# Re-partitioning the SBUF page pool of the attention phases: a separate two-slot pool, fewer general pages, and a new placement and load order for the reloaded Winograd operands

A Trainium2 kernel in Tile, reviewed for correctness before it was run.

## The reference

~~~python
import math
import jax, jax.numpy as jnp
from jax import lax
import numpy as np
D_MODEL = 1024
BATCH = 1
SEQ = 1024
DEPTH = 1
N_MEM = 256
MAX_POS_OFFSET = 1024
BLOCK = 128
RMS_EPS = 1e-6
NEG_INF = -1e30
MLA_HEADS = 8
MLA_NOPE = 64
MLA_ROPE = 32
MLA_V = 64
MLA_QK_DIM = MLA_NOPE + MLA_ROPE
MLA_Q_RANK = 384
MLA_KV_RANK = 256
ROPE_THETA = 10000.0
MLA_WIDTH = MLA_HEADS * MLA_V
DIL_PAIRS = ((128, 1), (512, 4), (2048, 16))
DIL_GROUPS = 3
DIL_HEADS_PER_GROUP = 4
DIL_HEADS = DIL_GROUPS * DIL_HEADS_PER_GROUP
DIL_HEAD_DIM = 128
DIL_WIDTH = DIL_HEADS_PER_GROUP * DIL_HEAD_DIM
MEM_HEADS = 4
MEM_HEAD_DIM = 128
MEM_WIDTH = MEM_HEADS * MEM_HEAD_DIM
N_BRANCH = 3
D_FF = 2816
CONV_WIDTH = 3
OFF_Q = MLA_Q_RANK
OFF_KV = OFF_Q + MLA_KV_RANK
OFF_KR = OFF_KV + MLA_ROPE
OFF_DIL = OFF_KR + 3 * DIL_HEADS * DIL_HEAD_DIM
OFF_MEMQ = OFF_DIL + MEM_WIDTH
D_IN = OFF_MEMQ + N_BRANCH * D_MODEL
kernel_name = "hybrid_mla_dilated_memory_convffn"
def _rms_norm(x, g):
    xf = x.astype(jnp.float32)
    y = xf * lax.rsqrt(jnp.mean(xf * xf, axis=-1, keepdims=True) + RMS_EPS)
    return (y * g.astype(jnp.float32)).astype(x.dtype)
def _rope(t, positions):
    half = t.shape[-1] // 2
    inv_freq = ROPE_THETA ** (-jnp.arange(half, dtype=jnp.float32) / half)
    ang = positions.astype(jnp.float32)[:, :, None, None] * inv_freq
    cos, sin = jnp.cos(ang), jnp.sin(ang)
    t1 = t[..., :half].astype(jnp.float32)
    t2 = t[..., half:].astype(jnp.float32)
    return jnp.concatenate([t1 * cos - t2 * sin, t2 * cos + t1 * sin], axis=-1).astype(t.dtype)
def _alibi_slopes(n):
    return jnp.exp2(-8.0 * jnp.arange(1, n + 1, dtype=jnp.float32) / n)
def _mla(c_q, c_kv, k_rope, positions, q_norm, w_uq, kv_norm, w_ukv):
    B, S, _ = c_q.shape
    q = (_rms_norm(c_q, q_norm) @ w_uq).reshape(B, S, MLA_HEADS, MLA_QK_DIM)
    q = jnp.concatenate([q[..., :MLA_NOPE], _rope(q[..., MLA_NOPE:], positions)], axis=-1)
    kv = (_rms_norm(c_kv, kv_norm) @ w_ukv).reshape(B, S, MLA_HEADS, MLA_NOPE + MLA_V)
    k_pe = jnp.broadcast_to(_rope(k_rope[:, :, None, :], positions), (B, S, MLA_HEADS, MLA_ROPE))
    k = jnp.concatenate([kv[..., :MLA_NOPE], k_pe], axis=-1)
    v = kv[..., MLA_NOPE:]
    n_blk = S // BLOCK
    q_blocks = (q * MLA_QK_DIM ** -0.5).reshape(B, n_blk, BLOCK, MLA_HEADS, MLA_QK_DIM).transpose(1, 0, 2, 3, 4)
    key_idx = jnp.arange(S)
    def attend(args):
        q_blk, blk = args
        s = jnp.einsum('bqhd,bkhd->bhqk', q_blk, k).astype(jnp.float32)
        q_idx = blk * BLOCK + jnp.arange(BLOCK)
        s = jnp.where(key_idx[None, :] <= q_idx[:, None], s, NEG_INF)
        p = jax.nn.softmax(s, axis=-1).astype(v.dtype)
        return jnp.einsum('bhqk,bkhd->bqhd', p, v)
    o = lax.map(attend, (q_blocks, jnp.arange(n_blk)))
    return o.transpose(1, 0, 2, 3, 4).reshape(B, S, MLA_WIDTH)
def _dilated_group(q, k, v, window, dilation, slopes):
    B, S, H, dh = q.shape
    span = window // dilation
    L = S // dilation
    n_blk = -(-L // BLOCK)
    Lp = n_blk * BLOCK
    def to_blocks(t):
        t = t.reshape(B, L, dilation, H, dh).transpose(0, 2, 3, 1, 4)
        t = jnp.pad(t, ((0, 0), (0, 0), (0, 0), (0, Lp - L), (0, 0)))
        return t.reshape(B, dilation, H, n_blk, BLOCK, dh)
    def band(t):
        prev = jnp.pad(t, ((0, 0), (0, 0), (0, 0), (1, 0), (0, 0), (0, 0)))[:, :, :, :-1]
        return jnp.concatenate([prev, t], axis=4)
    qb = to_blocks(q) * dh ** -0.5
    kb = band(to_blocks(k))
    vb = band(to_blocks(v))
    s = jnp.einsum('bdhnqe,bdhnke->bdhnqk', qb, kb).astype(jnp.float32)
    dist = jnp.arange(BLOCK)[:, None] + BLOCK - jnp.arange(2 * BLOCK)[None, :]
    key_sub = jnp.arange(n_blk)[:, None, None] * BLOCK - BLOCK + jnp.arange(2 * BLOCK)[None, None, :]
    valid = (dist >= 0) & (dist <= span) & (key_sub >= 0)
    alibi = -slopes.astype(jnp.float32)[:, None, None, None] * (dist * dilation).astype(jnp.float32)
    s = jnp.where(valid, s + alibi, NEG_INF)
    m = jnp.max(s, axis=-1, keepdims=True)
    e = jnp.exp(s - m)
    den = jnp.sum(e, axis=-1, keepdims=True)
    o = jnp.einsum('bdhnqk,bdhnke->bdhnqe', (e / den).astype(v.dtype), vb)
    lse = (m + jnp.log(den))[..., 0]
    o = o.reshape(B, dilation, H, Lp, dh)[:, :, :, :L].transpose(0, 3, 1, 2, 4).reshape(B, S, H, dh)
    lse = lse.reshape(B, dilation, H, Lp)[..., :L].transpose(0, 3, 1, 2).reshape(B, S, H)
    return o, lse
def _dilated_mixture(dil_qkv):
    B, S, _ = dil_qkv.shape
    qkv = dil_qkv.reshape(B, S, 3, DIL_GROUPS, DIL_HEADS_PER_GROUP, DIL_HEAD_DIM)
    slopes = _alibi_slopes(DIL_HEADS).reshape(DIL_HEADS_PER_GROUP, DIL_GROUPS).T
    outs, lses = [], []
    for g, (window, dilation) in enumerate(DIL_PAIRS):
        o, lse = _dilated_group(qkv[:, :, 0, g], qkv[:, :, 1, g], qkv[:, :, 2, g], window, dilation, slopes[g])
        outs.append(o)
        lses.append(lse)
    w = jax.nn.softmax(jnp.stack(lses, axis=0), axis=0)
    o_stack = jnp.stack(outs, axis=0)
    o = jnp.sum(w[..., None].astype(o_stack.dtype) * o_stack, axis=0)
    return o.reshape(B, S, DIL_WIDTH)
def _mem_attention(q, mem, g_mem, w_mem_kv):
    B, S, _ = q.shape
    M = mem.shape[1]
    kv = (_rms_norm(mem, g_mem) @ w_mem_kv).reshape(B, M, 2, MEM_HEADS, MEM_HEAD_DIM)
    qh = q.reshape(B, S, MEM_HEADS, MEM_HEAD_DIM) * MEM_HEAD_DIM ** -0.5
    s = jnp.einsum('bshd,bmhd->bhsm', qh, kv[:, :, 0]).astype(jnp.float32)
    p = jax.nn.softmax(s, axis=-1).astype(q.dtype)
    return jnp.einsum('bhsm,bmhd->bshd', p, kv[:, :, 1]).reshape(B, S, MEM_WIDTH)
def _conv_ffn(h, w_up, conv_w, conv_b, w_down):
    S = h.shape[1]
    u = h @ w_up
    u_pad = jnp.pad(u, ((0, 0), (CONV_WIDTH - 1, 0), (0, 0)))
    z = conv_b + conv_w[0] * u_pad[:, 0:S]
    for j in range(1, CONV_WIDTH):
        z = z + conv_w[j] * u_pad[:, j:j + S]
    gate, val = z[..., :D_FF], z[..., D_FF:]
    return (jax.nn.silu(gate) * val) @ w_down
def _layer(x, mem, positions, g_pre_mix, w_in, b_gate, mla_q_norm, w_uq, mla_kv_norm, w_ukv, g_mem, w_mem_kv,
           w_br_mla, w_br_dil, w_br_mem, w_o, g_post_mix, g_pre_ffn, w_ffn_up, conv_w, conv_b, w_ffn_down, g_post_ffn):
    B, S, _ = x.shape
    h = _rms_norm(x, g_pre_mix)
    proj = h @ w_in
    y_mla = _mla(proj[..., :OFF_Q], proj[..., OFF_Q:OFF_KV], proj[..., OFF_KV:OFF_KR], positions,
                 mla_q_norm, w_uq, mla_kv_norm, w_ukv)
    y_dil = _dilated_mixture(proj[..., OFF_KR:OFF_DIL])
    y_mem = _mem_attention(proj[..., OFF_DIL:OFF_MEMQ], mem, g_mem, w_mem_kv)
    gates = jax.nn.sigmoid((proj[..., OFF_MEMQ:] + b_gate).astype(jnp.float32)).astype(x.dtype)
    gates = gates.reshape(B, S, N_BRANCH, D_MODEL)
    merged = (gates[:, :, 0] * (y_mla @ w_br_mla)
              + gates[:, :, 1] * (y_dil @ w_br_dil)
              + gates[:, :, 2] * (y_mem @ w_br_mem))
    x = x + _rms_norm(merged @ w_o, g_post_mix)
    h2 = _rms_norm(x, g_pre_ffn)
    x = x + _rms_norm(_conv_ffn(h2, w_ffn_up, conv_w, conv_b, w_ffn_down), g_post_ffn)
    return x
def setup_inputs(seed: int = 0) -> dict:
    key = jax.random.key(seed)
    ks = jax.random.split(key, 24)
    f32 = jnp.float32
    def dense(k, fan_in, fan_out):
        return jax.random.normal(k, (DEPTH, fan_in, fan_out), f32) * fan_in ** -0.5
    def gain(k, n):
        return 1.0 + 0.05 * jax.random.normal(k, (DEPTH, n), f32)
    x = jax.random.normal(ks[0], (BATCH, SEQ, D_MODEL), f32)
    mem = jax.random.normal(ks[1], (BATCH, N_MEM, D_MODEL), f32)
    offset = jax.random.randint(ks[2], (BATCH, 1), 0, MAX_POS_OFFSET, dtype=jnp.int32)
    positions = (offset + jnp.arange(SEQ, dtype=jnp.int32)[None, :]).astype(jnp.int32)
    return {
        "x": x,
        "mem": mem,
        "positions": positions,
        "g_pre_mix": gain(ks[3], D_MODEL),
        "w_in": dense(ks[4], D_MODEL, D_IN),
        "b_gate": 0.1 * jax.random.normal(ks[5], (DEPTH, N_BRANCH * D_MODEL), f32),
        "mla_q_norm": gain(ks[6], MLA_Q_RANK),
        "w_uq": dense(ks[7], MLA_Q_RANK, MLA_HEADS * MLA_QK_DIM),
        "mla_kv_norm": gain(ks[8], MLA_KV_RANK),
        "w_ukv": dense(ks[9], MLA_KV_RANK, MLA_HEADS * (MLA_NOPE + MLA_V)),
        "g_mem": gain(ks[10], D_MODEL),
        "w_mem_kv": dense(ks[11], D_MODEL, 2 * MEM_WIDTH),
        "w_br_mla": dense(ks[12], MLA_WIDTH, D_MODEL),
        "w_br_dil": dense(ks[13], DIL_WIDTH, D_MODEL),
        "w_br_mem": dense(ks[14], MEM_WIDTH, D_MODEL),
        "w_o": dense(ks[15], D_MODEL, D_MODEL),
        "g_post_mix": gain(ks[16], D_MODEL),
        "g_pre_ffn": gain(ks[17], D_MODEL),
        "w_ffn_up": dense(ks[18], D_MODEL, 2 * D_FF),
        "conv_w": jax.random.normal(ks[19], (DEPTH, CONV_WIDTH, 2 * D_FF), f32) * CONV_WIDTH ** -0.5,
        "conv_b": 0.01 * jax.random.normal(ks[20], (DEPTH, 2 * D_FF), f32),
        "w_ffn_down": dense(ks[21], D_FF, D_MODEL),
        "g_post_ffn": gain(ks[22], D_MODEL),
    }
def reference(x, mem, positions, g_pre_mix, w_in, b_gate, mla_q_norm, w_uq, mla_kv_norm, w_ukv, g_mem, w_mem_kv,
              w_br_mla, w_br_dil, w_br_mem, w_o, g_post_mix, g_pre_ffn, w_ffn_up, conv_w, conv_b, w_ffn_down,
              g_post_ffn):
    for l in range(DEPTH):
        x = _layer(x, mem, positions, g_pre_mix[l], w_in[l], b_gate[l], mla_q_norm[l], w_uq[l], mla_kv_norm[l],
                   w_ukv[l], g_mem[l], w_mem_kv[l], w_br_mla[l], w_br_dil[l], w_br_mem[l], w_o[l], g_post_mix[l],
                   g_pre_ffn[l], w_ffn_up[l], conv_w[l], conv_b[l], w_ffn_down[l], g_post_ffn[l])
    return x
_drawn_inputs = setup_inputs
def setup_inputs(seed=0):
    import zlib
    import numpy as np
    out = dict(_drawn_inputs(seed))
    spreads = {}
    factors = {'mla_q_norm': 4.069, 'mla_kv_norm': 3.044, 'g_mem': 3.251, 'conv_b': 6.87}
    for name, (base, spread) in spreads.items():
        noise = np.random.default_rng([zlib.crc32(name.encode()), seed]).standard_normal(out[name].shape)
        drawn = base * np.exp(spread * noise) if base else spread * noise
        out[name] = __import__('jax').numpy.asarray(drawn.astype(out[name].dtype))
    for name, factor in factors.items():
        out[name] = (out[name] * factor).astype(out[name].dtype)
    return out
~~~

## The kernel before

This version passed the check below.

Parts that the change does not touch are left out, as marked.

~~~python
import math
from contextlib import ExitStack, contextmanager
import numpy as np
import concourse.bass as bass
import concourse.tile as tile
from concourse import mybir
from concourse._compat import with_exitstack
F32 = mybir.dt.float32
F32R = mybir.dt.float32r
BF16 = mybir.dt.bfloat16
I32 = mybir.dt.int32
AF = mybir.ActivationFunctionType
OP = mybir.AluOpType
AX = mybir.AxisListType
PSUM = bass.MemoryType.PSUM
DRAM = bass.MemoryType.DRAM
P = 128
S = 1024
D = 1024
NB = S // P
KD = D // P
NMEM = 256
EPS = 1e-6
MASKED = -1e30
QR, KVR, ROPE = 384, 256, 32
MLA_H, NOPE, MLA_V = 8, 64, 64
QK = NOPE + ROPE
OFF_DIL = QR + KVR + ROPE
DIL_HG, DH = 4, 128
DILS = (1, 4, 16)
PERM = (1, 4, 8)
SPAN = 128
OFF_MEMQ = OFF_DIL + 3 * 3 * DIL_HG * DH
OFF_GATE = OFF_MEMQ + 512
D_FF = 2816
NF = D_FF // P
MAGIC = 1.5 * 2.0 ** 23
# ... lines 38 to 46 left out
C_N = 1032
def _constants():
# ... lines 49 to 68 left out
    c[:, C_ROPE] = np.tile(np.float32(10000.0) ** (-np.arange(16, dtype=np.float32) / np.float32(16)), 8)
    c[:, C_ONE] = 1.0
    return c
NPG, NWR, NWH, NP, NPT, NRP, NO4 = 13, 4, 4, 3, 4, 5, 8
BRANCHES = ((2, "w_br_mem"), (0, "w_br_mla"), (1, "w_br_dil"))
DIRECT = 3
GATES = [(n, c) for n in (2, 0, 1) for c in range(0, 8, 2)]
class Kern:
    def __init__(self, tc, ctx, ins, out):
        self.tc, self.nc, self.out = tc, tc.nc, out
        self.i = ins
        self.sb = ctx.enter_context(tc.tile_pool(name="sb", bufs=1))
        self.where = {}
        self.dr = ctx.enter_context(tc.tile_pool(name="dr", bufs=1, space=DRAM))
        self.n = 0
    def name(self, s):
        self.n += 1
        return f"{s}_{self.n}"
    def t(self, tag, bufs, shape, dt=F32):
        return self.where.get(tag, self.sb).tile(shape, dt, tag=tag, bufs=bufs, name=self.name(tag))
    def pg(self, shape=(P, 1024), dt=F32):
        return self.t("pg", NPG, list(shape), dt)
    def pp(self, shape=(P, 1024), dt=F32):
        return self.t("p", NP, list(shape), dt)
    def pt(self, shape=(P, 1024), dt=F32R):
        return self.t("pt", NPT, list(shape), dt)
    def arena(self, dt=F32R, shape=(P, 2, 1024), tag="ht"):
        return self.t(tag, {"ht": self.n_ht, "hx": 2, "hT": 5, "hU": 1, "hV": 2}[tag], list(shape), dt)
    def small(self, w=1, h=P):
        return self.t("sm", 24, [P, 16])[:h, :w]
    def junk(self):
        return self.t("y", 2, [P, 1024], BF16)
    def yst(self, shape=(P, 512)):
        return self.t("y", 2, list(shape))
    def ps(self, tag, shape=(P, 512)):
        if tag not in self.banks:
            tag = "f"
        bufs = self.banks[tag]
        return self.psum.tile(list(shape), F32, tag=tag, bufs=bufs, name=self.name(tag))
    def hi(self, out, src, scale=1.0):
# ... lines 109 to 126 left out
    def w_cols(self, w, c0, n=256, k=KD, eng=None, page=False):
        kp = 1024 // n
        his, los = [], []
        for k0 in range(0, k, kp):
            kk = min(kp, k - k0)
            raw = self.pg((P, kk, n)) if page else self.t("wr", NWR, [P, kk, n])
            self.load(raw, w[k0 * P:(k0 + kk) * P, c0:c0 + n].rearrange("(k p) c -> p k c", p=P))
            h = self.t("wh", NWH, [P, kk, n], F32R)
            l = self.t("wl", NWH, [P, kk, n], F32R)
            self.split(h, l, raw, eng=eng if k0 else None)
            his.append(h)
# ... lines 138 to 176 left out
    def consts(self):
        nc = self.nc
        c = self.sb.tile([P, C_N], F32, tag="cst", bufs=1, name="cst")
# ... lines 180 to 186 left out
    def params(self):
# ... lines 188 to 190 left out
        par = self.sb.tile([P, 208], F32, tag="par", bufs=1, name="par")
# ... lines 192 to 210 left out
    def rope_table(self):
        nc = self.nc
        e = nc.vector
        w = self.pg((P, 8, P))
        a, b, n1, c = (w[:, j, :] for j in range(4))
        col = lambda k: self.cst[:, C_ROPE + k:C_ROPE + k + 1]
        pos = self.pg((P, P), I32)
        src = self.i["positions"]
        self.load(pos, bass.AP(tensor=src.tensor, offset=src.offset, ap=[[P, NB], [0, 16], [1, P]]))
# ... lines 220 to 237 left out
        self.tD = self.dr.tile([2, 16, S], F32, name="tD")
# ... lines 239 to 249 left out
    def new_h(self):
        self.hQ = {(x, y): [self.arena(shape=(P, 4, 512), tag="hx" if (x, y) == (0, 1) else "ht") for _ in range(2)]
                   for x in range(2) for y in range(2)}
        self.hT = [lambda k, half, hl=hl: self.hQ[k // 4, half][hl][:, k % 4, :] for hl in range(2)]
    def startup(self):
        nc, i = self.nc, self.i
        gm, gp = self.pg(), self.pg()
        mT = [[self.pt((P, 4, NMEM)) for _ in range(2)] for _ in range(2)]
        xs = [self.pp(), self.pp()]
        ss = self.small(2)
        for b in range(2):
# ... lines 261 to 273 left out
        def loads(b0):
            for b in (b0, b0 + 1):
                xl.append(self.pp() if b in (2, 4) else self.pg())
                self.load(xl[-1], i["x"][b * P:(b + 1) * P, :])
        def norms(b0):
# ... lines 279 to 281 left out
            r = self.rstd(ss, 2, D)
            for a in range(2):
                x = xl[b0 + a]
                if a:
                    nc.scalar.activation(x, x, AF.Copy, scale=r[:, a:a + 1])
                    nc.gpsimd.tensor_tensor(x, x, gp, op=OP.mult)
                else:
                    nc.vector.scalar_tensor_tensor(x, x, r[:, a:a + 1], gp, op0=OP.mult, op1=OP.mult)
        def blocks(b0):
            for q in range(4):
                tp = self.ps("t", (P, 2, 2 * P))
                for k in range(2):
                    for a in range(2):
                        nc.tensor.transpose(tp[:, k, a * P:(a + 1) * P], xl[b0 + a][:, (2 * q + k) * P:(2 * q + k + 1) * P],
                                            self.ident)
                sl = slice(b0 % 4 * P, (b0 % 4 + 2) * P)
                k = slice(2 * (q % 2), 2 * (q % 2) + 2)
                self.split(*[t[:, k, sl] for t in self.hQ[q // 2, b0 // 4]], tp)
        self.mk = [self.pg((P, 4, NMEM), F32R) for _ in range(2)]
        self.mv = [self.pg((P, 2, 512), F32R) for _ in range(2)]
        ws = [self.w_cols(i["w_mem_kv"], 0)]
        loads(0)
        for c in range(4):
            w = ws.pop()
            if c < 3:
                ws.append(self.w_cols(i["w_mem_kv"], 256 * (c + 1), eng=nc.gpsimd))
                loads(2 * c + 2)
            norms(2 * c)
            if c < 2:
                for j in range(2):
                    u = self.ps("u")
                    for k in range(KD):
                        self.mm3(u[:, :NMEM], w(k, j * P, P), [mem(0, k, 0, NMEM), mem(1, k, 0, NMEM)], k == 0, k == KD - 1)
                    h = 2 * c + j
                    self.split(self.mk[0][:, h, :], self.mk[1][:, h, :], u[:, :NMEM])
            else:
                for kt in range(2):
# ... lines 319 to 324 left out
    def spill_h(self):
        self.hD = self.dr.tile([4, P, 4, 512], F32, name="hD")
# ... lines 327 to 329 left out
    def spill_T(self):
        self.tTD = self.dr.tile([8, P, 4, 512], F32, name="tTD")
        B = {q: [[t[:, 2 * j:2 * j + 2, :] for j in range(2)] for t in self.hQ[q]] for q in self.hQ}
        T = self.winograd_rhs(B, lambda n: [[self.pg((P, 2, 512), F32R) for _ in range(2)] for _ in range(2)], True, True)
    def reload_h(self, ahead, pairs):
        T = {n: [None] * 2 for n in range(1, 5)}
        for n in (1, 2, 4, 3):
            for hl in range(2):
                T[n][hl] = self.arena(shape=(P, 4, 512), tag="hV" if n == 1 else "hU" if (n, hl) == (3, 1) else "hT")
        for x in range(2):
            self.hQ[x, 0] = [self.arena(shape=(P, 4, 512)) for _ in range(2)]
        def sums(n, hl):
            return self.load(T[n][hl].bitcast(F32), self.tTD[2 * (n - 1) + hl])
        def quarters(x):
            for hl in range(2):
                for j in range(2):
                    i = self.load(self.hQ[x, 0][hl][:, 2 * j:2 * j + 2].bitcast(F32),
                                  self.hD[2 * x + hl][:, 2 * j:2 * j + 2])
            return i
        for n, hl in ((1, 0), (1, 1), (2, 0), (4, 0), (4, 1), (2, 1)):
            i = sums(n, hl)
        with self.tc.issue_after(i.ins):
            sums(3, 0)
            i = quarters(0)
        with self.tc.issue_after(i.ins):
            raw = [ahead(two) for two in pairs]
        with self.tc.issue_after(self.last_load.ins):
            sums(3, 1)
            quarters(1)
        of = lambda t: [lambda k, hl=hl: t[hl][:, k, :] for hl in range(2)]
        self.B = {"B11": of(self.hQ[0, 0]), "B21": of(self.hQ[1, 0]), "B22": of(self.hQ[1, 1]),
                  **{f"T{n}": of(T[n]) for n in T}}
        return raw
    def pair_scores(self, q, k):
        s = self.ps("s", (P, 2, 256))
        for a in range(2):
            self.mm3(s[:, a, :], [q[0][a], q[1][a]], [k[0][a], k[1][a]], True, True)
        return s
    def mem_branch(self):
        nc, i = self.nc, self.i
        self.yD = self.dr.tile([3, 4, P, S], F32, name="yD")
        ws = [self.w_cols(i["w_in"], OFF_MEMQ + 256 * c) for c in range(2)]
        for c, w in enumerate(ws):
            if c == 1:
                self.spill_T()
            for j in range(2):
                h = 2 * c + j
                q = [self.pg(dt=F32R) for _ in range(2)]
                for half, u in self.feature_unit(w, j * P, self.hT):
                    sl = slice(512 * half, 512 * half + 512)
                    self.split(q[0][:, sl], q[1][:, sl], u, DH ** -0.5)
                for pr in range(4):
                    qs = [[q[hl][:, (2 * pr + a) * P:(2 * pr + a + 1) * P] for a in range(2)] for hl in range(2)]
                    ks = [[self.mk[hl][:, h, :]] * 2 for hl in range(2)]
                    s = self.pair_scores(qs, ks)
                    nm, den, ri = self.small(2), self.small(2), self.small(2)
                    nc.vector.tensor_reduce(nm, s, axis=AX.X, op=OP.max, negate=True)
                    p = self.pp((P, 2, 256))
                    for a in range(2):
                        nc.scalar.activation(p[:, a, :], s[:, a, :], AF.Exp, bias=nm[:, a:a + 1], accum_out=den[:, a:a + 1])
# ... lines 390 to 393 left out
                    for kt in range(2):
                        for a in range(2):
                            nc.tensor.transpose(tp[:, kt, a, :], p[:, a, kt * P:(kt + 1) * P], self.ident)
                    pT = [self.pt((P, 2, 2 * P)) for _ in range(2)]
                    tv = tp.rearrange("p k a q -> p k (a q)")
                    self.split(pT[0], pT[1], tv)
                    if pr % 2 == 0:
                        o = self.ps("o")
                    for kt in range(2):
                        self.mm3(o[:, 256 * (pr % 2):256 * (pr % 2) + 256],
                                 [self.mv[hl][:, kt, h * P:(h + 1) * P] for hl in range(2)],
                                 [pT[hl][:, kt, :] for hl in range(2)], kt == 0, kt == 1)
                    if pr % 2 == 1:
                        y = self.yst()
                        nc.scalar.copy(y, o)
                        nc.gpsimd.dma_start(self.yD[1, h][:, 512 * (pr // 2):512 * (pr // 2) + 512], y)
    def latents(self):
        nc, i = self.nc, self.i
        craw = [None] * 5
        self.cT = [[None] * 5 for _ in range(2)]
        def unit(j, w, m0, st):
            craw[j] = self.pg()
            for half, u in self.feature_unit(w, m0, self.hT):
                sl = slice(512 * half, 512 * half + 512)
                nc.scalar.copy(craw[j][:, sl], u)
                if j in (0, 3):
                    nc.scalar.activation(st[:, sl], u, AF.Square)
                else:
                    sq = self.yst()
                    nc.scalar.activation(sq, u, AF.Square)
                    nc.vector.tensor_tensor(st[:, sl], st[:, sl], sq, op=OP.add)
        def norm(js, st, dim):
            ss, so = self.small(8), self.ps("o")
            for b in range(NB):
                nc.tensor.matmul(so[:, b:b + 1], st[:, b * P:(b + 1) * P], self.cst[:, C_ONE:C_ONE + 1],
                                 start=b == 0, stop=True, skip_group_check=True)
            nc.vector.tensor_copy(ss, so[:, 0:8])
            rs = self.rstd(ss, 8, dim)
            for j in js:
                for hl in range(2):
                    self.cT[hl][j] = self.pg(dt=F32R)
            for half in range(2):
                bc = self.ps("t")
# ... lines 437 to 440 left out
                for j in js:
                    nc.vector.scalar_tensor_tensor(craw[j][:, sl], craw[j][:, sl], self.g_c[:, j:j + 1], bc,
                                                   op0=OP.mult, op1=OP.mult)
                    self.split(self.cT[0][j][:, sl], self.cT[1][j][:, sl], craw[j][:, sl])
        st = self.pp()
        w = self.w_cols(i["w_in"], 0)
        unit(0, w, 0, st)
        unit(1, w, P, st)
        w = self.w_cols(i["w_in"], 256, n=P)
        unit(2, w, 0, st)
        norm((0, 1, 2), st, QR)
        st = self.pp()
        w = self.w_cols(i["w_in"], QR)
        unit(3, w, 0, st)
        unit(4, w, P, st)
        raw = self.t("wr", NWR, [P, 8, ROPE])
        self.load(raw, i["w_in"][:, QR + KVR:OFF_DIL].rearrange("(k p) c -> p k c", p=P))
        wkr = self.t("wh", NWH, [P, 8, P], F32R)
        for d0 in (0, 64):
            self.split(wkr[:, :, d0:d0 + 32], wkr[:, :, d0 + 32:d0 + 64], raw)
        T = self.t("wr", NWR, [P, 1024])
        for j in range(2):
            self.load(T[64 * j:64 * j + 64], self.rope_rows(j, 0, S, 4))
        self.kpe = [self.pg(dt=F32R) for _ in range(2)]
        r = slice(64, 128)
        for half in range(2):
            sl = slice(512 * half, 512 * half + 512)
            u = self.ps("u")
            for k in range(KD):
                for hl in range(2):
                    nc.tensor.matmul(u, wkr[:, k, :], self.hT[hl](k, half), start=k == hl == 0,
                                     stop=k == KD - 1 and hl == 1)
            tmp = self.yst()
            nc.vector.tensor_tensor(tmp, u, T[:, sl], op=OP.mult)
            kp = self.ps("u")
            nc.tensor.matmul(kp, self.cst[:, C_E:C_E + P], tmp, start=True, stop=True)
            self.split(self.kpe[0][r, sl], self.kpe[1][r, sl], kp[r])
        self.cq = [lambda k, half, hl=hl: self.cT[hl][k][:, 512 * half:512 * half + 512] for hl in range(2)]
        self.ckv = [lambda k, half, hl=hl: self.cT[hl][3 + k][:, 512 * half:512 * half + 512] for hl in range(2)]
        self.mla_wq()
        norm((3, 4), st, KVR)
    def mla_wq(self):
        i = self.i
        self.wqs = []
        for k in range(3):
            raw = self.t("wr", NWR, [P, 8, QK])
            self.load(raw, i["w_uq"][k * P:(k + 1) * P, :].rearrange("p (h c) -> p h c", c=QK))
            w = [self.t(t, NWH, [P, 8, P], F32R) for t in ("wh", "wl")]
            self.split(w[0][:, :, :QK], w[1][:, :, :QK], raw)
            self.split(w[0][:, :, QK:], w[1][:, :, QK:], raw[:, :, NOPE:])
            self.wqs.append(w)
        self.qT = self.pg()
        self.nc.gpsimd.memset(self.qT[:NOPE], 1.0)
        for j in range(2):
            self.load(self.qT[64 + 32 * j:96 + 32 * j], self.rope_rows(j, 0, S, 2))
    def mla_start(self):
        nc, i = self.nc, self.i
        self.oD = self.dr.tile([2, MLA_H * MLA_V, S], F32, name="oD")
        self.den = self.t("den", 1, [P, MLA_H, NB])
        self.kA, self.qA, self.vA = [[self.arena(tag=t) for _ in range(2)] for t in ("hx", "ht", "ht")]
        for a in range(2):
            for hl in range(2):
                self.load(self.kA[a][64:128, hl, :].bitcast(F32), self.kpe[hl].bitcast(F32)[64:128, :])
        nc.scalar.activation(self.small(), self.ident[:, :1], AF.Exp)
        self.wkv = self.mla_wkv(0)
# ... lines 506 to 519 left out
            if h + 1 < MLA_H and h % 2 == 1:
                self.mla_k(h + 1)
            if h == 3:
                self.mla_v(1)
        self.nc.vector.reciprocal(self.den, self.den)
    def mla_wkv(self, hf):
        i = self.i
        raw = self.t("wr", NWR, [P, 2, 512])
        self.load(raw, i["w_ukv"][:, 512 * hf:512 * hf + 512].rearrange("(k p) c -> p k c", p=P))
        wkv = [self.t("wh", NWH, [P, 2, 2, 256], F32R), self.t("wl", NWH, [P, 2, 2, 256], F32R)]
        for k in range(2):
            ov = [w[:, k].rearrange("p t (h d) -> p h t d", d=64) for w in wkv]
            self.split(ov[0], ov[1], raw[:, k, :].rearrange("p (h t d) -> p h t d", t=2, d=64))
        return wkv
    def mla_v(self, hf):
        wkv = self.wkv
        pages = [self.vA[j // 2][:, j % 2, :] for j in range(4)]
        if hf == 1:
            pages[:2] = [self.pg(dt=F32R) for _ in range(2)]
        v = [p.rearrange("p (b h c) -> p b h c", b=2, c=P) for p in pages]
        n = 2
        for b2 in range(8 // n):
            u = self.ps("u", (P, n, 256))
            for a in range(n):
                b = n * b2 + a
                for k in range(2):
                    self.mm3(u[:, a, :], [self.cT[hl][3 + k][:, b * P:(b + 1) * P] for hl in range(2)],
                             [wkv[hl][:, k, 1, :] for hl in range(2)], k == 0, k == 1)
            for a in range(0, n, 2):
                d = v[(n * b2 + a) // 2]
                self.split(d[:, :, :, :64], d[:, :, :, 64:], u[:, a:a + 2, :].rearrange("p b (h c) -> p b h c", c=64))
        self.v = v
    def mla_k(self, h):
        m1 = 64 * (h % 4)
        wk = lambda k, m0, m: tuple(self.wkv[hl][:, k, 0, m1:m1 + m] for hl in range(2))
        for half, u in self.feature_unit(wk, 0, self.ckv, k=2):
            sl = slice(512 * half, 512 * half + 512)
# ... lines 557 to 566 left out
    def mla_scores(self, h, m):
# ... lines 568 to 571 left out
        for a in range(2):
            b = 2 * m + a
            L = P * (b + 1)
# ... lines 575 to 585 left out
            nc.vector.tensor_reduce(nm, sv, axis=AX.XY, op=OP.max, negate=True)
            p = self.pp() if a == 0 else self.t("wr", NWR, [P, 1024])
            nc.scalar.activation(p[:, :L].rearrange("p (c w) -> p c w", c=nch), sv, AF.Exp, bias=nm,
                                 accum_out=self.den[:, h, b:b + 1])
            ptile.append(p)
        return ptile
    def mla_pair(self, h, m, ptile):
# ... lines 593 to 595 left out
        for j2 in range(nk // 2):
# ... lines 597 to 602 left out
            if last:
                e = self.pt((P, 2, 3, P))
                self.split(e[:, 0], e[:, 1], tp[:, :3, :])
                rhs += [e[:, :, 0:2, :], e[:, :, 2, :]]
            else:
                e = self.pt((P, 2, 2, 2, P))
                tv = tp.rearrange("p (j a) q -> p j a q", j=2)
                self.split(e[:, :, 0], e[:, :, 1], tv)
                rhs += [e[:, 0], e[:, 1]]
        o = self.ps("o", (P, 2, 2, P))
        for j in range(nk):
            nc.tensor.matmul(o if j < nk - 1 else o[:, :, 1, :], self.v[j // 2][:, j % 2, h % 4, :], rhs[j],
                             start=j == 0, stop=j == nk - 1, skip_group_check=True)
        y = self.t("yo", 3, [P, 2, P])
        nc.scalar.copy(y, o[:, 0])
        nc.vector.tensor_tensor(y, y, o[:, 1], op=OP.add)
# ... lines 619 to 623 left out
    def dilated(self):
        self.dD = self.dr.tile([3, 4, P, S], F32, name="dD")
        self.aD = self.dr.tile([3, 4, S], F32, name="aD")
# ... lines 627 to 633 left out
        for i, (g, h) in enumerate(heads):
            while len(done) < 3 * i + 3:
                n = len(done) // 2
                pages = [self.t("rp", NRP, [P, 1024]) for _ in range(2)]
                if n == len(raw):
                    raw.append(ahead(pairs[n]))
                self.winograd(raw[n], self.B, self.t("S", 1, [P, 2, 4, P]), self.t("tt", 1, [P, 2, 512]), *pages,
                              [PERM[g1] for _, g1, _ in pairs[n]])
                done += pages
            if i == len(heads) - 1:
                self.gates_start()
# ... lines 645 to 653 left out
    def dil_head(self, g, h, q, k, v):
# ... lines 655 to 658 left out
        W = P if g == 2 else 256
# ... lines 660 to 730 left out
    def dil_stats(self):
        nc = self.nc
        sD = self.dr.tile([3, S, 8], F32, name="sD")
# ... lines 734 to 742 left out
    def dil_weights(self):
        nc = self.nc
        m, dn = [d[:, :, 0:4] for d in self.sn], [d[:, :, 4:8] for d in self.sn]
        z, t = [self.t(f"zt{x}", 1, [P, 8, 4]) for x in range(2)]
        tt = nc.vector.tensor_tensor
        tt(z, m[0], m[1], op=OP.min)
        tt(z, z, m[2], op=OP.min)
        for g in range(3):
            tt(m[g], z, m[g], op=OP.subtract)
        for g in range(3):
            nc.scalar.activation(m[g], m[g], AF.Exp)
        tt(z, m[0], dn[0], op=OP.mult)
        for g in (1, 2):
            tt(t, m[g], dn[g], op=OP.mult)
            tt(z, z, t, op=OP.add)
        nc.vector.reciprocal(t, z)
        sa = []
        for g in range(3):
            a = self.t("sa", 3, [P, 4, 8])
            tt(a, m[g].rearrange("p b h -> p h b"), t.rearrange("p b h -> p h b"), op=OP.mult)
            sa.append(a)
        return sa
# ... lines 765 to 811 left out
    def gate_pair(self, p, raw, us):
        nc = self.nc
        n, c = GATES[p]
        marks = self.winograd(raw, self.B, self.t("S", 1, [P, 2, 4, P]), self.t("tt", 1, [P, 2, 512]), *us)
        for j, u in enumerate(us):
            f = n * 8 + c + j
# ... lines 818 to 820 left out
    def gates_start(self):
        self.gD = self.dr.tile([3, KD, P, S], F32, name="gD")
        self.gate_pair(0, self.gate_weights(0), [self.t("rp", NRP, [P, 1024]) for _ in range(2)])
    def all_gates(self):
# ... lines 825 to 829 left out
        for p in range(1, len(GATES)):
# ... lines 831 to 833 left out
            if p == 1:
                with tc.issue_after(last):
                    sa = self.dil_weights()
            if p == 2:
                with tc.issue_after(end):
                    self.dil_rows(sa)
            for x, mark in enumerate((mid, last)):
                u = 2 * (p - 4) + x
                if 0 <= u < 12:
                    with tc.issue_after(mark):
                        self.dil_out(*units[u], *ao.pop(u))
            for u in (2 * (p - 2), 2 * (p - 2) + 1):
# ... lines 846 to 849 left out
    def merge(self):
# ... lines 851 to 854 left out
        for x, (n, c) in enumerate(steps):
# ... lines 856 to 858 left out
            if c == 0:
                yT = [[], []]
                if n == 0:
                    acc[0] = self.pg()
                for k in range(4):
                    src = self.pg() if n == 0 else self.t("wr", NWR, [P, 1024])
                    self.load(src, self.yD[(2, 0, 1)[br], k])
                    if n == 2:
                        h, l = self.pg(dt=F32R), self.pt()
                    else:
                        h = self.arena()
# ... lines 870 to 887 left out
        for c in range(KD):
            for half in range(2):
                m = [self.mrg[hl][half] for hl in range(2)]
                if c % 2 == 0:
                    for hl in range(2):
                        m[hl][c // 2] = (self.pg((P, 2, 512), F32R) if half == 0 else
                                         self.t(("wh", "wl")[hl], NWH, [P, 2, 512], F32R))
                self.split(m[0][c // 2][:, c % 2, :], m[1][c // 2][:, c % 2, :], acc[c][:, 512 * half:512 * half + 512])
    def out_proj(self):
# ... lines 897 to 903 left out
        for nm in ("g_post_mix", "g_pre_ffn"):
            g = self.pg() if nm in ("g_post_mix",) else self.t("wr", NWR, [P, 1024])
            self.load(g, self.bcast(i[nm]))
            gb.append(g)
        self.xD = self.dr.tile([S, D], F32, name="xD")
# ... lines 909 to 917 left out
        def rest(b, u):
            half, bb = b // 4, b % 4
            if bb == 0:
                for cp in range(4):
                    self.h2[0][half][cp] = self.pg((P, 2, 512), F32R)
                    self.h2[1][half][cp] = self.pt((P, 2, 512)) if half == 0 else self.pg((P, 2, 512), F32R)
            x = self.t("wr", NWR, [P, 1024])
            self.load(x, i["x"][b * P:(b + 1) * P, :])
            x1 = self.pp()
            sz, ss = self.small(2), self.small()
            for h in range(2):
# ... lines 929 to 935 left out
            nc.sync.dma_start(self.xD[b * P:(b + 1) * P, :], x1)
            hn = self.pp()
            self.norm_rows(hn, x1, gb[1])
            return hn
# ... lines 940 to 951 left out
    def winograd_rhs(self, B, new, paged=False, spill=False):
        nc = self.nc
        T = {n: new(n) for n in (1, 3, 2, 4)}
        v, g = nc.vector.tensor_tensor, nc.gpsimd.tensor_tensor
        for j in range(2):
            def whole(t, x, y, tt):
                tt(t, B[x, y][0][j].bitcast(F32), B[x, y][1][j].bitcast(F32), op=OP.add)
            def parts(n, t):
                self.split(T[n][0][j], T[n][1][j], t)
                if spill:
                    for hl in range(2):
                        nc.gpsimd.dma_start(self.tTD[2 * (n - 1) + hl][:, 2 * j:2 * j + 2, :], T[n][hl][j].bitcast(F32))
            a, b = [self.t("wr" if paged else t, NWR, [P, 2, 512]) for t in ("wh", "wl")]
            c = self.pp((P, 2, 512)) if paged else self.t("wr", NWR, [P, 2, 512])
            whole(a, 0, 0, g)
            whole(b, 0, 1, v)
# ... lines 968 to 997 left out
    def up_direct(self, f):
        raw = self.up_weights(f)
        us = [self.pp() for _ in range(2)]
        w = [[self.variant(raw[kh][:, :, gv, :]) for kh in range(2)] for gv in range(2)]
        for half in range(2):
# ... lines 1003 to 1011 left out
    def winograd(self, raw, B, S, tt, ug, uv, order=(1, 1)):
        nc = self.nc
        A = {(gv, kh): raw[kh][:, :, gv, :] for gv in range(2) for kh in range(2)}
        x, z, y, v = [self.ps("f") for _ in range(4)]
        u2, p5 = tt[:, 0, :], tt[:, 1, :]
        def seen(t, r):
            return t if r == 1 else t.rearrange("p (l r) -> p l r", r=r)
# ... lines 1019 to 1024 left out
        def product(out, src, b, start=True):
# ... lines 1026 to 1031 left out
            return i.ins
        pt, vt = nc.gpsimd.tensor_tensor, nc.vector.tensor_tensor
        pt(S[:, 0], A[1, 0], A[1, 1], op=OP.add)
        pt(S[:, 1], S[:, 0], A[0, 0], op=OP.subtract)
        product(x, A[0, 0], "B11")
        nc.scalar.copy(u2, x)
        product(z, S[:, 0], "T1")
        nc.scalar.copy(p5, z)
        pt(S[:, 0], A[0, 1], S[:, 1], op=OP.subtract)
        product(y, S[:, 1], "T2")
        vt(u2, u2, y, op=OP.add)
        pt(A[1, 0], A[0, 0], A[1, 0], op=OP.subtract)
        product(z, S[:, 0], "B22", False)
        mid = vt(to(0, 1), seen(u2, og), seen(z, og), op=OP.add)
# ... lines 1046 to 1048 left out
        last = vt(to(1, 0), seen(u2, ov), seen(v, ov), op=OP.add)
        pt(to(1, 1), to(1, 1), seen(p5, ov), op=OP.add)
        end = product(x, A[0, 1], "B21", False)
        nc.scalar.copy(to(0, 0), seen(x, og))
        return mid.ins, last.ins, end
    def ffn_up(self):
        nc = self.nc
        self.actD = self.dr.tile([NF, P, S], F32, name="actD")
        w2, w1, w0, cb = self.conv[2], self.conv[1], self.conv[0], self.conv[3]
        q = lambda x, y: [[self.h2[hl][y][2 * x + j] for j in range(2)] for hl in range(2)]
        def tiles(n):
            t = [self.arena(shape=(P, 4, 512)) for _ in range(2)]
            return [[t[hl][:, 2 * j:2 * j + 2] for j in range(2)] for hl in range(2)]
        def winograd(f):
            S, tt, ug, uv = self.pg((P, 2, 4, P)), self.pp((P, 2, 512)), self.pg(), self.pg()
            self.winograd(self.up_weights(f), B, S, tt, ug, uv)
            return ug, uv
        for f in range(NF):
            if f == DIRECT:
                B = self.winograd_rhs({(x, y): q(x, y) for x in range(2) for y in range(2)}, tiles)
            zs = []
            for gv, u in enumerate(self.up_direct(f) if f < DIRECT else winograd(f)):
                n = gv * NF + f
                z = self.pp()
                nc.scalar.activation(z, u, AF.Identity, scale=w2[:, n:n + 1], bias=cb[:, n:n + 1])
                nc.vector.scalar_tensor_tensor(z[:, 1:], u[:, :S - 1], w1[:, n:n + 1], z[:, 1:], op0=OP.mult, op1=OP.add)
# ... lines 1075 to 1079 left out
    def ffn_down(self):
# ... lines 1081 to 1084 left out
        seen = set()
        ring = ["wh", "wl", "pt"]
        def part(src):
            self.nv = (self.nv + 1) % 3
            tag = ring[self.nv]
            w = self.t(tag, NPT if tag == "pt" else NWH, [P, 2, 512], F32R)
            self.split(w[:, 0], w[:, 1], src)
            return w
# ... lines 1093 to 1110 left out
        for kc in (4, 3, 4):
            A = {x: [] for x in (11, 12, 21, 22)}
            B = {x: [] for x in (11, 12, 21, 22)}
            Sv, Tv = [], []
            for j in range(kc):
                f = 2 * (k0 + j)
                a, w = [self.pg(), self.pg()], [self.pg(), self.t("wr", NWR, [P, 1024])]
                for r in range(2):
                    self.load(a[r], self.actD[f + r])
# ... lines 1120 to 1160 left out
            if last:
                g = self.pg()
                self.load(g, self.bcast(i["g_post_ffn"]))
                product(A[12], B[21], "C11", order=1)
            k0 += kc
        ys = [self.pp(), self.pp(), self.pp(), self.t("wr", NWR, [P, 1024])]
        for z in (self.arena(F32), self.arena(F32)):
            ys += [z[:, 0], z[:, 1]]
        ys, xs = ys[4:] + ys[:4], []
        for b in (4, 5, 6, 7, 0, 1, 2, 3):
            x1 = self.pg()
            self.load(x1, self.xD[b * P:(b + 1) * P, :])
            xs.append(x1)
# ... lines 1174 to 1204 left out
            times_g(b, 0, nc.vector if b == 3 else nc.gpsimd)
            vt(st[:, b:b + 1], ss[0][:, b:b + 1], ss[1][:, b:b + 1], op=OP.add)
            r = self.rstd(st[:, b:b + 1], 1, D)
            for h in (0, 1):
                finish(b, h, r)
    def phase(self, **banks):
        self.banks = banks
        return self.tc.tile_pool(name=self.name("ps"), bufs=1, space=PSUM, reuse_waits="tile")
    @contextmanager
    def room(self, *tags):
        with ExitStack() as pools:
            before = dict(self.where)
            for tag in tags:
                self.where[tag] = pools.enter_context(self.tc.tile_pool(name=self.name("room"), bufs=1, reuse_waits="tile"))
            yield
            self.where = before
    def run(self):
        self.consts()
        self.n_ht = 6
        with self.room("ht"):
            with self.room("pg", "wh", "wl"), self.room("hx", "p", "pt", "yo"):
                with self.phase(u=3, s=2, t=2, o=1) as self.psum:
                    self.startup()
                    self.spill_h()
                    self.params()
                    self.rope_table()
                    self.mem_branch()
                    self.latents()
                    self.mla_start()
                with self.phase(u=1, s=2, t=2, o=1) as self.psum:
                    self.mla()
            self.variants = [("wv", 3)]
            with self.room("hT", "hU", "hV", "wv", "S", "tt"):
                with self.room("rp", "p2", "e", "ks", "qs", "vs"), self.phase(f=4, s=1, t=2, o=1) as self.psum:
                    self.dilated()
                with self.room("o4", "gp"), self.phase(f=8) as self.psum:
                    self.all_gates()
        self.n_ht = 8
        self.variants = [("wh", NWH), ("wl", NWH)]
        with self.room("ht", "pg", "pt", "wh", "wl", "p"), self.phase(f=8) as self.psum:
            self.merge()
            self.out_proj()
            self.ffn_up()
            self.ffn_down()
@with_exitstack
def kernel_body(ctx: ExitStack, tc: tile.TileContext, *args):
    ins = dict(zip(_INS + ["const"], args[:-1]))
    for n in _INS:
        ins[n] = ins[n][0]
    Kern(tc, ctx, ins, args[-1][0]).run()
_INS = ["x", "mem", "positions", "g_pre_mix", "w_in", "b_gate", "mla_q_norm", "w_uq", "mla_kv_norm", "w_ukv",
        "g_mem", "w_mem_kv", "w_br_mla", "w_br_dil", "w_br_mem", "w_o", "g_post_mix", "g_pre_ffn", "w_ffn_up",
        "conv_w", "conv_b", "w_ffn_down", "g_post_ffn"]
_OUTS = [((1, 1024, 1024), "float32")]
def kernel(**inputs):
    import concourse.bacc as _bacc
# ... lines 1261 to 1263 left out
    for name in _INS + ["const"]:
        a = _constants() if name == "const" else np.ascontiguousarray(inputs[name])
        arrays[f"in_{name}_dram"] = a
        args.append(nc.dram_tensor(f"in_{name}_dram", a.shape, mybir.dt.from_np(a.dtype), kind="ExternalInput").ap())
    for n, (shape, dtype) in enumerate(_OUTS):
        args.append(nc.dram_tensor(f"out_{n}_dram", shape, mybir.dt.from_np(np.dtype(dtype)), kind="ExternalOutput").ap())
    with tile.TileContext(nc, schedule_with_timeline_sim=True) as tc:
        kernel_body(tc, *args)
    r = _run(nc, [arrays], core_ids=[0])
# ... lines 1273 to 1275 left out
~~~

## The change

Two of the thirteen 4 KiB pages used by the startup, memory-attention and MLA phases become a pool of their own, `vx`. It serves in turn the memory keys `mk`, the rotated shared key `kpe`, and the two fresh value pages of the second MLA half. The two key/value latent pages `craw[3]` and `craw[4]` move to the `p` tag, so the remaining eleven `pg` pages suffice. The next phase then puts the last-loaded of the `T` operands, tag `hU`, over the late-freed `vx` bytes and the five `hT` tiles over `pg`, and loads `T3` high before `T2` low, so that reloads can start earlier while MLA finishes.

~~~diff
--- before.py
+++ after.py
@@ -86,9 +86,9 @@
         return f"{s}_{self.n}"
     def t(self, tag, bufs, shape, dt=F32):
         return self.where.get(tag, self.sb).tile(shape, dt, tag=tag, bufs=bufs, name=self.name(tag))
     def pg(self, shape=(P, 1024), dt=F32):
-        return self.t("pg", NPG, list(shape), dt)
+        return self.t("pg", self.n_pg, list(shape), dt)
     def pp(self, shape=(P, 1024), dt=F32):
         return self.t("p", NP, list(shape), dt)
     def pt(self, shape=(P, 1024), dt=F32R):
         return self.t("pt", NPT, list(shape), dt)
@@ -296,9 +296,9 @@
                                             self.ident)
                 sl = slice(b0 % 4 * P, (b0 % 4 + 2) * P)
                 k = slice(2 * (q % 2), 2 * (q % 2) + 2)
                 self.split(*[t[:, k, sl] for t in self.hQ[q // 2, b0 // 4]], tp)
-        self.mk = [self.pg((P, 4, NMEM), F32R) for _ in range(2)]
+        self.mk = [self.t("vx", 2, [P, 4, NMEM], F32R) for _ in range(2)]
         self.mv = [self.pg((P, 2, 512), F32R) for _ in range(2)]
         ws = [self.w_cols(i["w_mem_kv"], 0)]
         loads(0)
         for c in range(4):
@@ -345,12 +345,11 @@
                 for j in range(2):
                     i = self.load(self.hQ[x, 0][hl][:, 2 * j:2 * j + 2].bitcast(F32),
                                   self.hD[2 * x + hl][:, 2 * j:2 * j + 2])
             return i
-        for n, hl in ((1, 0), (1, 1), (2, 0), (4, 0), (4, 1), (2, 1)):
+        for n, hl in ((1, 0), (1, 1), (2, 0), (4, 0), (4, 1), (3, 0), (2, 1)):
             i = sums(n, hl)
         with self.tc.issue_after(i.ins):
-            sums(3, 0)
             i = quarters(0)
         with self.tc.issue_after(i.ins):
             raw = [ahead(two) for two in pairs]
         with self.tc.issue_after(self.last_load.ins):
@@ -411,9 +410,9 @@
         nc, i = self.nc, self.i
         craw = [None] * 5
         self.cT = [[None] * 5 for _ in range(2)]
         def unit(j, w, m0, st):
-            craw[j] = self.pg()
+            craw[j] = self.pg() if j < 3 else self.pp()
             for half, u in self.feature_unit(w, m0, self.hT):
                 sl = slice(512 * half, 512 * half + 512)
                 nc.scalar.copy(craw[j][:, sl], u)
                 if j in (0, 3):
@@ -460,9 +459,9 @@
             self.split(wkr[:, :, d0:d0 + 32], wkr[:, :, d0 + 32:d0 + 64], raw)
         T = self.t("wr", NWR, [P, 1024])
         for j in range(2):
             self.load(T[64 * j:64 * j + 64], self.rope_rows(j, 0, S, 4))
-        self.kpe = [self.pg(dt=F32R) for _ in range(2)]
+        self.kpe = [self.t("vx", 2, [P, 1024], F32R) for _ in range(2)]
         r = slice(64, 128)
         for half in range(2):
             sl = slice(512 * half, 512 * half + 512)
             u = self.ps("u")
@@ -534,9 +533,9 @@
     def mla_v(self, hf):
         wkv = self.wkv
         pages = [self.vA[j // 2][:, j % 2, :] for j in range(4)]
         if hf == 1:
-            pages[:2] = [self.pg(dt=F32R) for _ in range(2)]
+            pages[:2] = [self.t("vx", 2, [P, 1024], F32R) for _ in range(2)]
         v = [p.rearrange("p (b h c) -> p b h c", b=2, c=P) for p in pages]
         n = 2
         for b2 in range(8 // n):
             u = self.ps("u", (P, n, 256))
@@ -1219,11 +1218,11 @@
             yield
             self.where = before
     def run(self):
         self.consts()
-        self.n_ht = 6
+        self.n_ht, self.n_pg = 6, NPG - 2
         with self.room("ht"):
-            with self.room("pg", "wh", "wl"), self.room("hx", "p", "pt", "yo"):
+            with self.room("vx", "pg", "wh", "wl"), self.room("hx", "p", "pt", "yo"):
                 with self.phase(u=3, s=2, t=2, o=1) as self.psum:
                     self.startup()
                     self.spill_h()
                     self.params()
@@ -1233,14 +1232,14 @@
                     self.mla_start()
                 with self.phase(u=1, s=2, t=2, o=1) as self.psum:
                     self.mla()
             self.variants = [("wv", 3)]
-            with self.room("hT", "hU", "hV", "wv", "S", "tt"):
+            with self.room("hU", "hT", "hV", "wv", "S", "tt"):
                 with self.room("rp", "p2", "e", "ks", "qs", "vs"), self.phase(f=4, s=1, t=2, o=1) as self.psum:
                     self.dilated()
                 with self.room("o4", "gp"), self.phase(f=8) as self.psum:
                     self.all_gates()
-        self.n_ht = 8
+        self.n_ht, self.n_pg = 8, NPG
         self.variants = [("wh", NWH), ("wl", NWH)]
         with self.room("ht", "pg", "pt", "wh", "wl", "p"), self.phase(f=8) as self.psum:
             self.merge()
             self.out_proj()
~~~

## The check

The check is the build for the chip, then a run in the instruction-level simulator with its race detector on. The run must end, and the outputs must be finite and agree with the reference within bounds. The ways it can end:

A. it passes
B. a data race: two accesses to the same memory (SBUF, PSUM or DRAM) that nothing orders, a PSUM bank conflict among them
C. a semaphore race: a wait that different increments can meet, or an increment or clear that is not ordered with a wait and can change what the wait sees
D. deadlock or hang: instructions wait on each other for ever, whether the build finds the cycle, the simulator stops, or the run times out
E. NaN or inf turns up in an output or on the way
F. wrong values: finite, but they differ from the reference by more than the check allows
G. a read of memory that was never written or still holds another tile's data, or an access out of bounds
H. the build refuses the kernel: no space, an operand or instruction that the hardware rules do not allow, or a check of the builder such as low-precision accumulation
I. the chip stops the program with an error

## The review, before the run

The main risk is slot starvation, because `pg` falls from 13 to 11 and `p` gains two long-lived tiles. A shortage would show as a deadlock at build.

**`pg`, startup.** The visible tiles are `gm`, `gp`, six of the eight `x` blocks (b=2 and b=4 use `pp`) and `mv` twice, which makes 10. The two `mk` tiles left the tag as two slots left the pool, so any hidden tile here has the same room as before.

**`pg`, parameters, rope table and memory branch.** `mk` stays live until the last `pair_scores`. The old code had 13 − 2 = 11 slots for everything else, and so does the new code. The 16 streamed pages of `spill_T` and the `q` pairs see the same pressure.

**`pg`, latents.** This is the place that deserves the least trust, since `mk` is dead and its slots would once have been available.
- `craw[0..2]` plus six `cT` pages make 9.
- After `norm((0, 1, 2))` the `craw` pages are gone, leaving 6.
- `qT` makes 7, and the four `cT[hl][3..4]` pages make 11, exactly `NPG - 2`.
- No later release is needed for this to fit. The old code reached 6+2+2+1+4 = 15 wanted pages against 13, and relied on `kpe` being released early.

**`pg`, MLA.** Ten `cT` pages plus `qT` stay live, again 11. The old code added the two `mla_v(1)` pages and was full at 13. A hidden `pg` temporary in the later heads would already have stuck there, for instance in `mla_k(6)` at h=5.

**`p`, three slots.** First writes run: first `st`, `craw[3]`, second `st`, `craw[4]`.
- The first three fill the tag. `craw[4]` waits for the first `st`, whose last readers are the `so` matmuls of `norm((0, 1, 2))`. Those are earlier in the code and do not depend on `craw[4]`.
- `mla_wq` and the `kpe` code use `wr`, `wh`, `wl`, `y`, `vx` and `pg`, not `p`.
- The second `st` is free once `so` of the last norm is done, and both `craw` pages after its second half. The MLA `p` tiles come later.
- Even a hidden one-at-a-time `p` temporary in the norm would have the slot of `st`.

**`vx`, two slots, three generations.** Each generation is exactly two tiles of 4 KiB.
- `mk` is last read in `mem_branch`, before `kpe` is written.
- `kpe` is last read by the `mla_start` loads into `kA[a][64:128, hl, :]`, which fill both `kA` tiles, so no later head needs it.
- `mla_v(1)` runs at `h == 3`. Tile orders its writes behind those DMA reads.
- `kA` waits for `hx`, freed after the last `hT` matmul, which does not wait on the value pages.

**Uninitialised bytes.** `kpe` is written only on `r = slice(64, 128)` and read only on `[64:128]`. `mk` is filled for four heads. The value pages are filled completely by the two 64-wide halves.

**Space.** 8 + 44 KiB equals the former 52 KiB. Swapping `hU` and `hT` leaves `hV` and everything after it at the same offset.

**Reload order.** `hT` still receives five tiles: T2 twice, T4 twice and T3 high. They are now first written as (2,0), (4,0), (4,1), (3,0), (2,1). `i` is still `sums(2, 1)` when `quarters(0)` is chained by `issue_after`. `sums(3, 1)` on `hU` waits for the last MLA value reads and still follows `last_load`. No MLA instruction depends on it, so there is no cycle. `reuse_waits="tile"` orders the overlay, as for the other rooms.

**Attributes.** `n_pg` is set after `consts()`, whose visible part takes its tile directly from `self.sb`. It is restored to `NPG` before merge and FFN. The `vx` room covers every use of the tag.

**Numerics and PSUM.** No arithmetic, dtype or accumulation flag changes.

Chances: A 87%, B 1%, C 1%, D 5%, E 0.5%, F 1.5%, G 1%, H 2.5%, I 0.5%.

Forecast: A

## The result

The version passed the check. It also gave the right result on a Trainium2 chip.

## An earlier try

An earlier version of this change deadlocked:

~~~text
DeadlockException: Deadlock detected!
Tile pg_400_2023 (needed by I-2034, InstTensorTensor from kernel.py::113) is waiting for a slot of tag 'pg' of pool 'room_4' (bufs=11); all of that tag's slots are held by pg_348_1752, pg_349_1753, pg_350_1754, pg_351_1755, pg_352_1756, pg_353_1757, pg_366_1854, pg_391_1995, pg_397_2020, pg_398_2021, pg_399_2022.
Tile u_421_2133 (needed by I-2134, InstMatmult from kernel.py::121) is waiting for a slot of tag 'u' of pool 'ps_11' (bufs=3); all of that tag's slots are held by u_418_2096, u_419_2107, u_420_2118.
If the tiles on a line above must be live at the same time, raise bufs= for their tag or give some of them another tag.
  line 1269, in kernel: with tile.TileContext(nc, schedule_with_timeline_sim=True) as tc:
~~~

From that version to this one:

~~~diff
--- before.py
+++ after.py
@@ -405,19 +405,19 @@
                     if pr % 2 == 1:
                         y = self.yst()
                         nc.scalar.copy(y, o)
                         nc.gpsimd.dma_start(self.yD[1, h][:, 512 * (pr // 2):512 * (pr // 2) + 512], y)
     def latents(self):
         nc, i = self.nc, self.i
         craw = [None] * 5
         self.cT = [[None] * 5 for _ in range(2)]
         def unit(j, w, m0, st):
-            craw[j] = self.pg()
+            craw[j] = self.pg() if j < 3 else self.pp()
             for half, u in self.feature_unit(w, m0, self.hT):
                 sl = slice(512 * half, 512 * half + 512)
                 nc.scalar.copy(craw[j][:, sl], u)
                 if j in (0, 3):
                     nc.scalar.activation(st[:, sl], u, AF.Square)
                 else:
                     sq = self.yst()
                     nc.scalar.activation(sq, u, AF.Square)
                     nc.vector.tensor_tensor(st[:, sl], st[:, sl], sq, op=OP.add)
~~~

## Which parts matter

Each of these was run through the same check:

- the change without its part at lines 90 to 90 (from `return self.t("pg", NPG, list(shape), dt)`) of the kernel before: was refused by the build ("ValueError: Not enough space for pool "room_9" with 16 kb per partition, max_allocated=0 in MemoryType.SB. There was 11.125 kb per partition left /   Pool allocated at kernel.py:1217 /   line 1270, in kernel: kernel_body(tc, *args)")
- the change without its part at lines 300 to 352 (from `self.mk = [self.pg((P, 4, NMEM), F32R) for _ in range(2)]`) of the kernel before: passed the check
- the change without its part at lines 415 to 415 (from `craw[j] = self.pg()`) of the kernel before: deadlocked ("DeadlockException: Deadlock detected! / Tile pg_400_2023 (needed by I-2034, InstTensorTensor from kernel.py::113) is waiting for a slot of tag 'pg' of pool 'room_4' (bufs=11); all of that tag's slots are held by pg_348_1752, pg_349_1753, pg_350_1754, pg_351_1755, pg_352_1756, pg_353_1757, pg_366_1854, pg_391_1995, pg_397_2020, pg_398_2021, pg_399_2022. / Tile u_421_2133 (needed by I-2134, InstMatmult from kernel.py::121) is waiting for a slot of tag 'u' of pool 'ps_11' (bufs=3); all of that tag's slots are held by u_418_2096, u_419_2107, u_420_2118.")

## Why

The latents are the risky place, and the earlier try pins the reason down. It already had `n_pg` at 11 and still took `craw[3]` and `craw[4]` from `pg`. The tile numbers can be counted, assuming one `u` name per half in the hidden `feature_unit` and none in `split`.

- `pg_348` to `pg_353` are the six `cT` pages of `norm((0, 1, 2), st, QR)`.
- Two `bc`, one `st` and six weight tiles follow, so `craw[3]` is 363. Two `u` tiles later, `craw[4]` is `pg_366`.
- Twenty-four further names bring `qT` to `pg_391`, a printed number, which supports the assumption.
- `pg_397` to `pg_400` are the four `cT` pages of `norm((3, 4), st, KVR)`.

In code order `pg_366` is first written in `unit(4, w, P, st)`, and `pg_400` is first written later, in the last norm. The wanted pages were 6 + 2 + 1 + 4 = 13 against 11. `craw[3]` is absent from the holders. Its half-1 work could run early, because `pg_397` and `pg_398` had slots, and its page then served `pg_399`.

The last page could not be found. `craw[4]` is freed only after the splits that write `cT[1][4]`, and that tile, `pg_400`, was waiting for a page. The other holders are needed by MLA. The `u` line of the message involves later-numbered tiles and reads as a consequence; the lines that would confirm it are left out.

`craw[j] = self.pg() if j < 3 else self.pp()` breaks the cycle. The `pg` demand becomes 6 + 1 + 4 = 11, with no release needed beyond those of `craw[0..2]` and the earlier pages. In `p`, the order is first `st`, `craw[3]`, second `st`, `craw[4]`. The fourth tile takes the slot of the first `st`, whose `so` matmuls come earlier in the code. The run with only this part left out deadlocked with the same message.

Before the change, the same moment wanted 15 pages against 13. By this count at least one `kpe` page had to be freed early and lent to a `cT` tile. Once `kpe` sits in `vx`, those slots cannot be lent to `pg`. That is why moving two tiles and two slots together was not neutral.

The reduction to 11 is also needed. With `pg` back at 13 slots the build refused `room_9`: 16 kb wanted, 11.125 kb left. Counting room names places `pt` there, four pages of 4 KiB. With the 8 KiB returned, 19.125 kb covers `pt` and the 3 kb of `yo`, leaving about 0.125 kb.

The two `vx` slots serve three generations: `mk`, `kpe`, and the `mla_v(1)` pages. In the printed code the readers of each generation come before the writers of the next. The last printed `kpe` readers are the loads in `mla_start`, while `mla_v(1)` runs at `h == 3`. Tile orders each reuse behind those reads, and the race detector passed.

Moving `mk` to `vx` and issuing `sums(3, 0)` earlier are not needed to pass: the kernel without them passed. In both orders `i` is the load that `quarters(0)` follows, and `hT` takes the same five tiles.

The `hU`/`hT` swap and the moves of `kpe` and the value pages were not run separately. No run shown measures whether the reloads start earlier.

## On a chip

A simulator pass is not a chip run, and this change moves reloads over freshly freed pages. This version also gave the right result on a Trainium2 chip, which closes the question for that run; nothing shown says how many runs were made.

## The review in hindsight

The forecast was right, and its deciding step was the count in the latents: "`qT` makes 7, and the four `cT[hl][3..4]` pages make 11, exactly `NPG - 2`". The earlier try and the run without the `craw` line failed at that very place, which the review had named as deserving the least trust.

The `p` order was also worked out correctly, with `craw[4]` waiting for the first `st`. The remark that the old code wanted 15 pages against 13 and relied on an early release of `kpe` fits the deadlock report.

One step was left undone. The review did not count the same point with `craw` still on `pg`, 6 + 2 + 1 + 4 = 13 against 11, nor note that `craw[4]` cannot be freed before the splits into `cT[1][4]`. That would have shown that the `craw` line is what holds the change together. It does not affect the verdict.

## What to carry to other kernels

When slots are carved out of a shared tag into a private one, recount the peak of the old tag even if as many tiles leave as slots: the shared tag may have been lending a freed slot to another tile at the tightest moment. Look for a tile whose last reader is, or must come after, the instruction that first writes a waiting tile of the same tag, because it cannot supply that waiting tile's slot. Moving such a source to another tag can break that cycle; then recount both tags, and check that the new tag's own first-write order finds earlier releases.
